# A change to a kernel

A Trainium2 kernel in Tile for eight cores. Each change is traced through the code before it is run; then its result is given, and at the end why.

## The inputs

From the reference program:

~~~python
D_MODEL = 1024
BATCH = 1
SEQ = 256
DEPTH = 1
MEM_LEN = 256
D_CONV = D_MODEL
CONV_KERNEL = 31
D_SHORT = D_MODEL
SHORT_KERNEL = 3
D_POOL = D_MODEL
POOL_WINDOWS = (2, 4, 8, 16)
N_POOL_GROUPS = 4
POOL_GROUP = D_POOL // N_POOL_GROUPS
N_BRANCHES = 3
D_IN_PROJ = 2 * D_CONV + 3 * D_SHORT + D_POOL + N_BRANCHES * D_MODEL
N_XHEADS = 4
XHEAD_DIM = D_MODEL // N_XHEADS
N_EXPERTS = 32
TOP_K = 4
D_EXPERT = D_MODEL
SWIGLU_LIMIT = 7.0
SWIGLU_ALPHA = 1.702
EXPERT_BLOCK = 128
DEEPNORM_ALPHA = float((2 * DEPTH) ** 0.25)
DEEPNORM_BETA = float((8 * DEPTH) ** -0.25)
LN_EPS = 1e-5
kernel_name = "hybrid_conv_pool_xattn_moe_deepnorm"
~~~

The reference program's inputs, by name, type and shape, before any split over the cores:

~~~text
x: bfloat16 [1, 256, 1024]
mem: bfloat16 [1, 256, 1024]
mem_ln_g: bfloat16 [1024]
mem_ln_b: bfloat16 [1024]
w_in: bfloat16 [1, 1024, 9216]
b_in: bfloat16 [1, 9216]
conv_a_w: bfloat16 [1, 31, 1024]
conv_a_b: bfloat16 [1, 1024]
ln_a_g: bfloat16 [1, 1024]
ln_a_b: bfloat16 [1, 1024]
w_a_out: bfloat16 [1, 1024, 1024]
b_a_out: bfloat16 [1, 1024]
conv_b_w: bfloat16 [1, 3, 1024]
w_b_out: bfloat16 [1, 1024, 1024]
pool_w: bfloat16 [1, 4, 256, 256]
pool_scale: bfloat16 [1, 1024]
w_mix_out: bfloat16 [1, 1024, 1024]
ln1_g: bfloat16 [1, 1024]
ln1_b: bfloat16 [1, 1024]
w_xq: bfloat16 [1, 1024, 1024]
w_xk: bfloat16 [1, 1024, 1024]
w_xv: bfloat16 [1, 1024, 1024]
w_xo: bfloat16 [1, 1024, 1024]
ln2_g: bfloat16 [1, 1024]
ln2_b: bfloat16 [1, 1024]
router_w: bfloat16 [1, 1024, 32]
router_b: bfloat16 [1, 32]
w_gu: bfloat16 [1, 32, 1024, 2048]
b_gu: bfloat16 [1, 32, 2048]
w_down: bfloat16 [1, 32, 1024, 1024]
b_down: bfloat16 [1, 32, 1024]
ln3_g: bfloat16 [1, 1024]
ln3_b: bfloat16 [1, 1024]
~~~

## The kernel

This version passes the check below. Parts that the changes do not touch are left out, as marked.

~~~python
from contextlib import ExitStack
import ml_dtypes
import numpy as np
import concourse.bass as bass
from concourse import mybir
BF = mybir.dt.bfloat16
F32 = mybir.dt.float32
HF = mybir.dt.float16
ALU = mybir.AluOpType
AF = mybir.ActivationFunctionType
# ... lines 11 to 19 stand in the diff
def input_shard_spec():
    return {
        "conv_a_w": (None, None, ALL),
        "conv_a_b": (None, ALL),
        "w_a_out": (None, None, HEAD),
        "b_a_out": (None, HEAD),
        "conv_b_w": (None, None, ALL),
        "w_b_out": (None, None, HEAD),
        "pool_w": (None, HEAD, None, None),
        "pool_scale": (None, HEAD),
        "w_mix_out": (None, HEAD, None),
        "w_xq": (None, None, HEAD),
        "w_xk": (None, None, HEAD),
        "w_xv": (None, None, HEAD),
        "w_xo": (None, HEAD, None),
        "w_gu": (None, ALL, None, None),
        "b_gu": (None, ALL, None),
        "w_down": (None, ALL, None, None),
        "b_down": (None, ALL, None),
    }
def _tables():
    p = np.arange(128)
    ident = np.eye(128)
    g4 = 0.25 * (p[:, None] % 32 == p[None, :] % 32)
    upper = p[:, None] < p[None, :]
    sel = np.zeros((128, 2, 32))
    for b in range(2):
        sel[p, b, b * 16 + p % 16] = 1.0
    selh = np.zeros((128, 32))
    selh[p, (p // 16 % 2) * 16 + p % 16] = 1.0
    iota = np.broadcast_to(np.arange(C)[None, :], (128, C))
    common = np.concatenate([ident, g4, upper, sel.reshape(128, 64), selh, iota], axis=1).astype(np.float32)
    selq = np.zeros((24, 6, 128))
    for i in range(6):
        for q in range(4):
            selq[i * 4 + q, i, q * 32:(q + 1) * 32] = 1.0
    own = np.zeros((8, 128, 64 + 16 + 128))
    for c in range(8):
        for b in range(2):
            for j in range(16):
                own[c, c * 16 + j, b * 32 + b * 16 + j] = 1.0
        w = 2 ** (c // 2 + 1)
        own[c, :, 64:80] = (np.arange(16) < w)[None, :]
        own[c, :, 80:208] = np.minimum((c % 2) * 128 + np.arange(128) + 1, w)[None, :]
    return common, selq.reshape(24, 768).astype(np.float32), own.astype(np.float32)
def kernel(tc, ins, outs):
    nc = tc.nc
    bf = ml_dtypes.bfloat16
    common_np, selq_np, own_np = _tables()
    common_d = nc.inline_tensor(common_np.astype(bf), name="common_tab")
    selq_d = nc.inline_tensor(selq_np.astype(bf), name="selq_tab")
    own_d = nc.inline_tensor(own_np.astype(bf), name="own_tab")
    NCOM = common_np.shape[1]
    pid = nc.partition_id()
    grp = pid // 2
    half = pid % 2
    groups = [list(range(8))]
    def dep(a, b):
        tc.add_manual_dep(a.ins, b.ins.name, mybir.DependencyInfo(mybir.DependencyClass.Sync, mybir.DependencyReason.DATA), reason="order")
    V, S, G, T = nc.vector, nc.scalar, nc.gpsimd, nc.tensor
    es = ExitStack()
# ... lines 81 to 91 stand in the diff
    r_x1 = shr.tile([128, 8, 128], HF, name="r_x1")
    r_att = shr.tile([128, 1024], HF, name="r_att")
    r_h = shr.tile([128, 2, 1024], HF, name="r_h")
    r_g = shr.tile([128, 2, 32], BF, name="r_g")
    r_ff = shr.tile([128, 2, 1024], BF, name="r_ff")
    recvs = [r_a, r_b, r_mix, r_x1, r_att, r_h, r_g, r_ff]
    hist = []
    def load(out, in_, chain=True):
        d = nc.sync.dma_start(out=out, in_=in_)
        if chain:
            if len(hist) >= DEPTH:
                dep(d, hist[-DEPTH])
# ... lines 104 to 110 stand in the diff
    ident = common[:, 0:128]
    upper = common[:, 256:384]
# ... lines 113 to 158 stand in the diff
        dsrc = kp(ins["w_down"][0, e])
        for n in range(4):
            for h in range(2):
                specs.append((("g", e, n, h), [128, 8, 256], gsrc[:, :, h * 1024 + n * 256:h * 1024 + n * 256 + 256]))
        for n in range(4):
            specs.append((("d", e, n), [128, 2, 1024], dsrc[:, 2 * n:2 * n + 2, :]))
    wt = {}
    def load_weights(lo, hi, pool):
        for key, shape, src in specs[lo:hi]:
# ... lines 168 to 174 stand in the diff
        tot = 0
        for o_, s_ in pairs:
            tot += cc.remote_dma_broadcast_einops(o_, s_, remote_sem=cc.sems[i], **kw)
        return tot
    pse = ExitStack()
    psf = pse.enter_context(tc.psum_pool(name="psf", bufs=1))
    def bank(tag, bufs, dt=F32, shape=None):
        return psf.tile(shape or [128, 512], dt, tag=tag, bufs=bufs, name=tag)
    def gp(dt=F32, shape=None):
# ... lines 184 to 196 stand in the diff
    nhalf = cst.tile([128, 1], F32, name="nhalf")
# ... lines 198 to 204 stand in the diff
            for b in range(2):
                T.transpose(pt[:, kk, b * 128:(b + 1) * 128], x[:, b, (2 * k2 + kk) * 128:(2 * k2 + kk + 1) * 128], ident)
        (V.tensor_copy if k2 % 2 else S.copy)(xT[:, 2 * k2:2 * k2 + 2, :], pt[:])
    ppar = gp(BF, [128, 64])
    T.transpose(ppar[:], prow[:], ident[0:64, 0:64])
    par = cst.tile([128, 64], F32, name="par")
    V.tensor_copy(par[:], ppar[:])
# ... lines 212 to 381 stand in the diff
        for r in range(2 * h, 2 * h + 2):
# ... lines 383 to 399 stand in the diff
            T.matmul(pmx[:], mT[:, oc, :], wmix[:, oc, n * 512:(n + 1) * 512], start=(oc == 0), stop=(oc == 1))
        if n:
            S.mul(s_mix[:, 512:1024], pmx[:], 0.5 / ALPHA)
# ... lines 403 to 455 stand in the diff
        T.matmul(pl[:], selq[:, i * 128:(i + 1) * 128], lnrow[:], start=True, stop=True)
        t_ = cst.tile([128, 256], BF, name=f"lnp{i}")
        S.copy(t_[:], pl[:])
        lnp.append(t_)
    pbg = gp(BF, [128, 64])
    T.transpose(pbg[:], bgr[:], ident[0:64, 0:64])
    bgu = cst.tile([128, 64], F32, name="bgu")
    V.tensor_copy(bgu[:], pbg[:])
    rw = cst.tile([128, 8, 32], F32, name="rw")
# ... lines 465 to 475 stand in the diff
    def layer_norm(ps, gi, outs_):
        eps = EPS / ALPHA ** 2
        st = act.tile([128, 6], F32, tag="lnst", name="lnst")
        V.bn_stats(st[:], ps[:])
        mv = act.tile([128, 2], F32, tag="lnmv", name="lnmv")
        V.bn_aggr(mv[:], st[:])
        V.scalar_tensor_tensor(mv[:, 1:2], mv[:, 0:1], mv[:, 0:1], mv[:, 1:2], ALU.mult, ALU.add)
        pst = bank("y", 2, F32, [128, 2])
        T.matmul(pst[:], g4f[:], mv[:], start=True, stop=True)
        m2 = act.tile([128, 2], F32, tag="lnm2", name="lnm2")
        V.tensor_copy(m2[:], pst[:])
        nv = act.tile([128, 1], F32, tag="lnnv", name="lnnv")
        V.scalar_tensor_tensor(nv[:], m2[:, 0:1], m2[:, 0:1], m2[:, 1:2], ALU.mult, ALU.subtract)
        rs = act.tile([128, 1], F32, tag="lnrs", name="lnrs")
        rstd_small(rs[:], nv[:], eps, -1.0)
        n_ = act.tile([128, 256], F32, tag="lnn", name="lnn")
        V.scalar_tensor_tensor(n_[:], ps[:], m2[:, 0:1], lnp[gi][:], ALU.subtract, ALU.mult)
        for o_ in outs_:
            V.scalar_tensor_tensor(o_, n_[:], rs[:], lnp[gi + 1][:], ALU.mult, ALU.add)
    def hilo_acc(hi, full, name):
        lo = act.tile([128, 256], HF, name=name)
        V.tensor_tensor(lo[:], full[:], hi[:], ALU.subtract)
        a_ = bank("acc", 1, F32, [128, 256])
# ... lines 499 to 504 stand in the diff
    x1 = act.tile([128, 256], F32, name="x1")
    layer_norm(acc, 0, [x1h[:], x1[:]])
    px1 = bank("y", 2, HF, [128, 2, 128])
    for j in range(2):
        T.transpose(px1[:, j, :], x1h[:, j * 128:(j + 1) * 128], identh[:])
    s_x1 = act.tile([128, 4, 2, 128], HF, name="s_x1")
    for b in range(2):
        src = px1[:].rearrange("p j (q b t) -> p b q j t", q=4, b=2)[:, b]
        dst = s_x1[:, 0, b, :].rearrange("p (q j t) -> p q j t", q=4, j=2)
# ... lines 514 to 519 stand in the diff
    for k2 in range(2):
        for eng in ((V.tensor_copy, S.copy)[k2],):
            eng(x1c[:, 4 * k2:4 * k2 + 4, :].rearrange("p k (R t) -> p k R t", R=8),
                r_x1[:, :, k2 * 64:(k2 + 1) * 64].rearrange("p R (k t) -> p k R t", k=4))
    psc = bank("y", 2, F32, [128, 256])
    for k in range(8):
        T.matmul(psc[:], x1c[:, k, :], Am[:, k, :], start=(k == 0), stop=(k == 7))
    mx = act.tile([128, 1], F32, name="mx")
    V.reduce_max(mx[:], psc[:], AX.X)
    nmx = act.tile([128, 1], F32, name="nmx")
    V.tensor_scalar(nmx[:], mx[:], -1.0, None, ALU.mult)
    pr = act.tile([128, 256], HF, name="pr")
    sm = act.tile([128, 1], F32, name="sm")
    S.activation(pr[:], psc[:], AF.Exp, bias=nmx[:], accum_out=sm[:])
    ppt = bank("conv", 1, HF, [128, 2, 128])
    for j in range(2):
        T.transpose(ppt[:, j, :], pr[:, j * 128:(j + 1) * 128], identh[:])
    prT = act.tile([128, 2, 128], HF, name="prT")
    V.tensor_copy(prT[:], ppt[:])
    sma = act.tile([128, 1], F32, name="sma")
    V.tensor_scalar(sma[:], sm[:], ALPHA, None, ALU.mult)
    rsm = act.tile([128, 1], F32, name="rsm")
    V.reciprocal(rsm[:], sma[:])
    s_att = act.tile([128, 1024], HF, name="s_att")
    for n in range(2):
        po = bank("y", 2)
        for j in range(2):
            T.matmul(po[:], prT[:, j, :], Bm[:, j, n * 512:(n + 1) * 512], start=(j == 0), stop=(j == 1))
        if n:
            S.mul(s_att[:, 512:1024], po[:], rsm[:])
        else:
            V.tensor_scalar(s_att[:, 0:512], po[:], rsm[:], None, ALU.mult)
    inc = send(4, [(r_att[:], s_att[:])], rearrange="R (S p) f -> S (R p) f")
    cc.wait_inc(cc.sems[4], inc, acquire=[r_att[:]])
    selsum_half(acc2, r_att)
    s_h = act.tile([128, 256], HF, name="s_h")
    h = act.tile([128, 256], F32, name="h")
    layer_norm(acc2, 2, [h[:], s_h[:]])
    inc_h = send(5, [(r_h[:, :, q * 256:(q + 1) * 256], s_h[q * 32:(q + 1) * 32, :]) for q in range(4)],
                 repeat="R (b p) f -> S (R p) b f", sizes={"b": 2})
    pht = bank("y", 2, F32, [128, 2, 128])
    for j in range(2):
        T.transpose(pht[:, j, :], h[:, j * 128:(j + 1) * 128], identf[:])
    hT = act.tile([128, 2, 128], F32, name="hT")
    S.copy(hT[:], pht[:])
    plg = bank("y", 2, F32, [32, 32])
# ... lines 566 to 569 left out
    V.tensor_tensor(lg[:], plg[:], rb[:], ALU.add)
# ... lines 571 to 573 left out
    V.tensor_scalar(nm8[:], t8[:, 0:1], -1.0, None, ALU.mult)
    ex = act.tile([32, 32], F32, name="ex")
    S.activation(ex[:], lg[:], AF.Exp, bias=nm8[:])
    em = act.tile([32, 32], F32, name="em")
    esum = act.tile([32, 1], F32, name="esum")
    V.scalar_tensor_tensor(em[:], lg[:], t8[:, 3:4], ex[:], ALU.is_ge, ALU.mult, accum_out=esum[:])
    er = act.tile([32, 1], F32, name="er")
    V.reciprocal(er[:], esum[:])
    s_g = act.tile([32, 32], BF, name="s_g")
    V.tensor_scalar(s_g[:], em[:], er[:], None, ALU.mult)
    inc_g = send(6, [(r_g[:], s_g[:])], repeat="R (b p) f -> S (R p) b f", sizes={"b": 2})
    hlo = act.tile([128, 256], HF, name="hlo")
    V.tensor_tensor(hlo[:], h[:], s_h[:], ALU.subtract)
    cc.wait_inc(cc.sems[6], inc_g, acquire=[r_g[:]])
    g4 = moe.tile([128, 2, 4], F32, name="g4")
    V.tensor_copy(g4[:], r_g[:, :, bass.ds(pid * 4, 4)])
    mk = moe.tile([128, 2, 4], BF, name="mk")
    V.tensor_scalar(mk[:], g4[:], 0.0, None, ALU.is_gt)
    ppos = bank("conv", 1, F32, [128, 2, 4])
    T.matmul(ppos[:, 0, :], upper, mk[:, 0, :], start=True, stop=True)
    T.matmul(ppos[:, 1, :], onesb[:], mk[:, 0, :], start=True, stop=False)
    T.matmul(ppos[:, 1, :], upper, mk[:, 1, :], start=False, stop=True)
    pos = moe.tile([128, 2, 4], F32, name="pos")
    V.tensor_scalar(pos[:], mk[:], -4096.0, 4096.0, ALU.mult, ALU.add)
    V.tensor_tensor(pos[:], pos[:], ppos[:], ALU.add)
    oh = moe.tile([128, 4, 2, C], BF, name="oh")
    gw = moe.tile([128, 4, 2, C], BF, name="gw")
    for e in range(4):
        for b in range(2):
            V.tensor_scalar(oh[:, e, b, :], iota, pos[:, b, e:e + 1], None, ALU.is_equal)
    g4b = moe.tile([128, 2, 4], BF, name="g4b")
    V.tensor_copy(g4b[:], g4[:])
    g4h = moe.tile([128, 2, 4], F32, name="g4h")
    V.tensor_scalar(g4h[:], g4[:], 0.5 / 1.0, None, ALU.mult)
    pse.close()
    with tc.psum_pool(name="psm", bufs=1, reuse_waits="tile") as pq:
        cc.wait_inc(cc.sems[5], inc_h, acquire=[r_h[:]])
        xg = moe.tile([128, 4, 8, C], HF, name="xg")
        gT = moe.tile([4, 2, 128], BF, name="gT")
        gwT = moe.tile([C, 4, 2, 128], BF, name="gwT")
        yacc = [[pq.tile([128, 512], F32, name=f"ya{b}{n}") for n in range(2)] for b in range(2)]
        def pdt(n, shape=None, dt=F32):
            return pq.tile(shape or [128, 512], dt, tag=f"pd{n}", name=f"pd{n}")
        def gather(e):
            for kh in range(2):
                pgx = pdt(kh, [128, 4, C])
                for k in range(4):
                    for b in range(2):
                        T.matmul(pgx[:, k, :], r_h[:, b, (4 * kh + k) * 128:(4 * kh + k + 1) * 128], oh[:, e, b, :], start=(b == 0), stop=(b == 1))
                (V.tensor_copy if kh else S.copy)(xg[:, e, 4 * kh:4 * kh + 4, :], pgx[:])
        def combine_prep():
            pgt = pdt(0, [4, 2, 128], BF)
            for b in range(2):
                T.transpose(pgt[:, b, :], g4b[:, b, :], ident)
            S.copy(gT[:], pgt[:])
            for e in range(4):
                for b in range(2):
                    V.tensor_scalar(gw[:, e, b, :], oh[:, e, b, :], g4h[:, b, e:e + 1], None, ALU.mult)
                pgw = pdt(1 - e % 2, [C, 2, 128], BF)
                for b in range(2):
                    T.transpose(pgw[:, b, :], gw[:, e, b, :], ident)
                S.copy(gwT[:, e], pgw[:])
# ... lines 636 to 648 stand in the diff
            for n in range(4):
                pg_ = pq.tile([128, 4, C], F32, name="pgu", bufs=2)
                for h_ in range(2):
                    for s in range(2):
                        for k in range(8):
                            T.matmul(pg_[:, h_ * 2 + s, :], wt["g", e, n, h_][:, k, s * 128:(s + 1) * 128], xg[:, e, k, :],
                                     start=(k == 0), stop=(k == 7))
                gub = moe.tile([128, 4, C], BF, name="gub", bufs=2)
                bsl = bgu[:, e * 16:(e + 1) * 16].rearrange("p (h n s) -> p n h s", h=2, n=4)[:, n]
                V.tensor_tensor(gub[:].rearrange("p (h s) c -> p h s c", h=2), pg_[:].rearrange("p (h s) c -> p h s c", h=2),
                                bsl.unsqueeze(3).to_broadcast([128, 2, 2, C]), ALU.add)
                gm = moe.tile([128, 2, C], BF, name="gm", bufs=2)
                V.tensor_scalar(gm[:], gub[:, 0:2, :], 7.0, None, ALU.min)
                tt = moe.tile([128, 2, C], BF, name="tt", bufs=2)
                S.activation(tt[:], gm[:], AF.Tanh, scale=0.851)
                um = moe.tile([128, 2, C], BF, name="um", bufs=2)
                V.tensor_scalar(um[:], gub[:, 2:4, :], 7.0, -7.0, ALU.min, ALU.max)
                ug = moe.tile([128, 2, C], BF, name="ug", bufs=2)
                V.scalar_tensor_tensor(ug[:], um[:], 1.0, gm[:], ALU.add, ALU.mult)
                V.scalar_tensor_tensor(ae[:, 2 * n:2 * n + 2, :], tt[:], 1.0, ug[:], ALU.add, ALU.mult)
                if n == 0 and e == 0:
                    combine_prep()
                if n == 2 and e < 3:
                    gather(e + 1)
            ye = moe.tile([C, 1024], BF, name="ye", bufs=2)
            pd = [pdt(n, [C, 512]) for n in range(2)]
            for k in range(8):
                for n in range(2):
                    T.matmul(pd[n][:], ae[:, k, :], wt["d", e, k // 2][:, k % 2, n * 512:(n + 1) * 512], start=(k == 0), stop=(k == 7))
            V.tensor_copy(ye[:, 0:512], pd[0][:])
            S.copy(ye[:, 512:1024], pd[1][:])
            for n in range(2):
                for b in range(2):
                    T.matmul(yacc[b][n][:], gwT[:, e, b, :], ye[:, n * 512:(n + 1) * 512], start=False, stop=(e == 3))
        s_ff = moe.tile([128, 2, 1024], BF, name="s_ff")
        for b in range(2):
            for n in range(2):
                if n:
                    S.mul(s_ff[:, b, 512:1024], yacc[b][n][:], 1.0 / ALPHA)
                else:
                    V.tensor_scalar(s_ff[:, b, 0:512], yacc[b][n][:], 1.0 / ALPHA, None, ALU.mult)
    inc = send(7, [(r_ff[:], s_ff[:])], rearrange="R (S p) b f -> S (R p) b f")
    psf = es.enter_context(tc.psum_pool(name="psl", bufs=1, reuse_waits="tile"))
    acc3 = bank("acc", 1, F32, [128, 256])
    T.matmul(acc3[:], identh[:], s_h[:], start=True, stop=False, skip_group_check=True)
    T.matmul(acc3[:], identh[:], hlo[:], start=False, stop=False, skip_group_check=True)
    cc.wait_inc(cc.sems[7], inc, acquire=[r_ff[:]])
    for q in range(4):
        for b in range(2):
            T.matmul(acc3[q * 32:(q + 1) * 32, :], sel[:, b, :], r_ff[:, b, q * 256:(q + 1) * 256], start=False, stop=(b == 1), skip_group_check=True)
    s_o = moe.tile([128, 256], BF, name="s_o")
    layer_norm(acc3, 4, [s_o[:]])
    cce.close()
    r_outv = moe.tile([128, 2, 1024], BF, name="r_out")
    with tc.collective(replica_groups=groups, shared_outs=[r_outv[:]], sems=1) as c2:
        tot = 0
        for q in range(4):
            tot += c2.remote_dma_broadcast_einops(r_outv[:, :, q * 256:(q + 1) * 256], s_o[q * 32:(q + 1) * 32, :], remote_sem=c2.sems[0],
                                                  repeat="R (b p) f -> S (R p) b f", sizes={"b": 2})
        c2.wait_inc(c2.sems[0], tot, acquire=[r_outv[:]])
    nc.sync.dma_start(out=outs[0][0].rearrange("(b p) d -> p b d", p=128), in_=r_outv[:])
    es.close()
~~~

## The check

Each version is built for the chip and then run in the instruction-level simulator with its race detector on. The run must end, and the outputs must be finite and agree with the reference within bounds. A version can fail by a data race, a semaphore race, a deadlock, NaN or inf, wrong values, a read of memory that it has not written, or a refusal by the build. The simulator fills memory that was never written with NaN and refuses most reads of bytes that still belong to an earlier tile. Tile gives a tile its slot at its first write; tiles of one tag take their slots in the order in which the code first writes them, while other ready work may be reordered; a deadlock over slots is found when the kernel is built.

## Change 1, to the kernel above

~~~diff
--- before.py
+++ after.py
@@ -11,9 +11,9 @@
 AX = mybir.AxisListType
 ALPHA = float(2 ** 0.25)
 EPS = 1e-5
-C = 96
-NA = 14
-NB = 16
+C = 80
+NR = 27
+NB = 3
 DEPTH = 3
 ALL = ("core_a", "core_b", "hbm")
 HEAD = ("core_a", "core_b")
@@ -81,11 +81,11 @@
     cst = es.enter_context(tc.sbuf_pool(name="cst", bufs=1))
     shr = es.enter_context(tc.sbuf_pool(name="shr", bufs=1))
     act = es.enter_context(tc.sbuf_pool(name="act", bufs=1))
-    ringa = es.enter_context(tc.sbuf_pool(name="ringa", bufs=NA))
-    mxs = ExitStack()
-    mxp = mxs.enter_context(tc.sbuf_pool(name="mxp", bufs=1))
-    p1s = ExitStack()
-    p1 = p1s.enter_context(tc.sbuf_pool(name="p1", bufs=1))
+    ring = es.enter_context(tc.sbuf_pool(name="ring", bufs=NR))
+    eps_ = ExitStack()
+    ep = eps_.enter_context(tc.sbuf_pool(name="ep", bufs=1, side="right"))
+    def slot(shape, dt, name):
+        return ring.tile(shape, dt, tag="w", name=name)
     r_a = shr.tile([128, 8, 128], HF, name="r_a")
     r_b = shr.tile([128, 8, 128], BF, name="r_b")
     r_mix = shr.tile([128, 1024], BF, name="r_mix")
@@ -104,7 +104,7 @@
             hist.append(d)
         return d
     kp = lambda ap: ap.rearrange("(k p) c -> p k c", p=128)
-    x = p1.tile([128, 2, 1024], BF, name="x")
+    x = slot([128, 2, 1024], BF, "x")
     load(x[:], ins["x"][0].rearrange("(b p) d -> p b d", p=128))
     common = cst.tile([128, NCOM], BF, name="common")
     nc.scalar.dma_start(out=common[:], in_=common_d[:])
@@ -113,46 +113,75 @@
     sel = common[:, 384:448].rearrange("p (b m) -> p b m", b=2)
     selh = common[:, 448:480]
     iota = common[:, 480:480 + C]
-    prow = p1.tile([64, 128], BF, name="prow")
+    prow = ep.tile([64, 128], BF, name="prow")
     V.memset(prow[:], 0.0)
-    prow2 = p1.tile([32, 128], BF, name="prow2")
+    prow2 = ep.tile([32, 128], BF, name="prow2")
     b_in_src = ins["b_in"][0].rearrange("(k r) -> k r", k=9)
     nc.scalar.dma_start(out=prow[0:5, :], in_=b_in_src[0:5, bass.ds(pid * 128, 128)])
     nc.scalar.dma_start(out=prow[13:44, :], in_=ins["conv_a_w"][0])
     nc.scalar.dma_start(out=prow[44:47, :], in_=ins["conv_b_w"][0])
     nc.scalar.dma_start(out=prow[47:48, :], in_=ins["conv_a_b"][:, :])
-    wi = p1.tile([128, 5, 8, 128], BF, name="wi")
-    wj = p1.tile([128, 4, 8, 256], BF, name="wj")
+    wi01 = slot([128, 2, 8, 128], BF, "wi01")
+    wi34 = slot([128, 2, 8, 128], BF, "wi34")
+    wi2 = slot([128, 8, 128], BF, "wi2")
+    wi = {0: wi01[:, 0], 1: wi01[:, 1], 3: wi34[:, 0], 4: wi34[:, 1], 2: wi2[:]}
+    xT = slot([128, 8, 256], BF, "xT")
     w_in_src = kp(ins["w_in"][0])
-    load(wi[:, 0], w_in_src[:, :, bass.ds(pid * 128, 128)])
-    load(wi[:, 1], w_in_src[:, :, bass.ds(pid * 128 + 1024, 128)])
+    load(wi[0], w_in_src[:, :, bass.ds(pid * 128, 128)])
+    load(wi[1], w_in_src[:, :, bass.ds(pid * 128 + 1024, 128)])
     for oc in range(2):
         load(prow[5 + 4 * oc:9 + 4 * oc, :], b_in_src[5:9, bass.ds(grp * 256 + oc * 128, 128)], chain=False)
     load(prow[48:50, :], ins["b_a_out"][0].rearrange("(k r) -> k r", k=2), chain=False)
     load(prow[50:52, :], ins["pool_scale"][0].rearrange("(k r) -> k r", k=2), chain=False)
-    load(wi[:, 3], w_in_src[:, :, bass.ds(pid * 128 + 3072, 128)])
-    load(wi[:, 4], w_in_src[:, :, bass.ds(pid * 128 + 4096, 128)])
-    load(wi[:, 2], w_in_src[:, :, bass.ds(pid * 128 + 2048, 128)])
+    load(wi[3], w_in_src[:, :, bass.ds(pid * 128 + 3072, 128)])
+    load(wi[4], w_in_src[:, :, bass.ds(pid * 128 + 4096, 128)])
+    load(wi[2], w_in_src[:, :, bass.ds(pid * 128 + 2048, 128)])
     own = cst.tile([128, 208], BF, name="own")
     load(own[:], own_d[bass.ds(pid, 1), :, :].rearrange("o p f -> (o p) f"), chain=False)
     selown = own[:, 0:64].rearrange("p (b m) -> p b m", b=2)
-    load(wj[:, 0], w_in_src[:, :, bass.ds(grp * 256 + 5120, 256)])
+    wj = [None] * 4
+    def load_wj(i):
+        wj[i] = slot([128, 8, 256], BF, "wj")
+        load(wj[i][:], w_in_src[:, :, bass.ds(grp * 256 + 5120 + i * 1024, 256)])
+    load_wj(0)
     for i, n in enumerate(["ln_a_g", "ln_a_b"]):
         load(prow2[8 * i:8 * i + 8, :], ins[n][0].rearrange("(k r) -> k r", k=8), chain=False)
     for i, n in enumerate(["mem_ln_g", "mem_ln_b"]):
         load(prow2[16 + 8 * i:24 + 8 * i, :], ins[n][:].rearrange("(k r) -> k r", k=8), chain=False)
+    mem = slot([128, 2, 1024], BF, "mem")
+    load(mem[:], ins["mem"][0].rearrange("(b p) d -> p b d", p=128))
     for i in range(1, 4):
-        load(wj[:, i], w_in_src[:, :, bass.ds(grp * 256 + 5120 + i * 1024, 256)])
-    wb = mxp.tile([128, 8, 256], BF, name="wb")
-    load(wb[:], kp(ins["w_b_out"][0]))
-    wp = mxp.tile([128, 2, 256], BF, name="wp")
+        load_wj(i)
+    wts = {}
+    def load_mat(n, shape, src):
+        wts[n] = slot(shape, BF, n)
+        load(wts[n][:], kp(src))
+        return wts[n]
+    wb = load_mat("wb", [128, 8, 256], ins["w_b_out"][0])
+    wp = ep.tile([128, 2, 256], BF, name="wp")
     load(wp[:], kp(ins["pool_w"][0, 0]))
-    wa = mxp.tile([128, 8, 256], BF, name="wa")
-    load(wa[:], kp(ins["w_a_out"][0]))
-    wmix = mxp.tile([128, 2, 1024], BF, name="wmix")
-    load(wmix[:], kp(ins["w_mix_out"][0]))
+    wk = load_mat("wk", [128, 8, 256], ins["w_xk"][0])
+    wv = load_mat("wv", [128, 8, 256], ins["w_xv"][0])
+    wa = load_mat("wa", [128, 8, 256], ins["w_a_out"][0])
+    selq = ep.tile([24, 768], BF, name="selq")
+    load(selq[:], selq_d[:], chain=False)
+    lnrow = ep.tile([24, 256], BF, name="lnrow")
+    for i, n in enumerate(["ln1_g", "ln1_b", "ln2_g", "ln2_b", "ln3_g", "ln3_b"]):
+        load(lnrow[4 * i:4 * i + 4, :], ins[n][0].rearrange("(q j) -> q j", q=4), chain=False)
+    wq = load_mat("wq", [128, 8, 256], ins["w_xq"][0])
+    wo = load_mat("wo", [128, 2, 1024], ins["w_xo"][0])
+    wmix = load_mat("wmix", [128, 2, 1024], ins["w_mix_out"][0])
+    rwb = ep.tile([128, 8, 32], BF, name="rwb")
+    load(rwb[:], kp(ins["router_w"][0]))
+    rbb = ep.tile([32, 32], BF, name="rbb")
+    load(rbb[:], ins["router_b"][0].partition_broadcast(32), chain=False)
+    bgr = ep.tile([64, 128], BF, name="bgr")
+    load(bgr[:], ins["b_gu"][0].rearrange("e (n p) -> (e n) p", p=128), chain=False)
     bdn = act.tile([4, 1024], BF, name="bdn")
     load(bdn[:], ins["b_down"][0], chain=False)
+    memn = slot([128, 2, 1024], HF, "memn")
+    memT = slot([128, 8, 256], HF, "memT")
+    wqT = slot([128, 2, 1024], BF, "wqT")
     specs = []
     for e in range(4):
         gsrc = kp(ins["w_gu"][0, e])
@@ -168,7 +197,7 @@
             t_ = pool.tile(shape, BF, tag="w", name="w")
             load(t_[:], src)
             wt[key] = t_
-    load_weights(0, 8, ringa)
+    load_weights(0, NR, ring)
     cce = ExitStack()
     cc = cce.enter_context(tc.collective(replica_groups=groups, shared_outs=[r[:] for r in recvs], sems=8))
     def send(i, pairs, **kw):
@@ -184,13 +213,13 @@
         return bank("g", 4, dt, shape)
     onesb = cst.tile([128, 128], BF, name="onesb")
     V.memset(onesb[:], 1.0)
-    wz = p1.tile([128, 512], BF, name="wz")
+    wz = ep.tile([128, 512], BF, name="wz")
     G.memset(wz[:], 0.0)
     def warm(n):
         pw_ = gp()
         for _ in range(n):
             T.matmul(pw_[:], onesb[:], wz[:], start=True, stop=True)
-    warm(8)
+    warm(16)
     identf = cst.tile([128, 128], F32, name="identf")
     identh = cst.tile([128, 128], HF, name="identh")
     g4f = cst.tile([128, 128], F32, name="g4f")
@@ -198,7 +227,6 @@
     V.memset(nhalf[:], -0.5)
     onesh = cst.tile([128, 128], HF, name="onesh")
     V.memset(onesh[:], 1.0)
-    xT = p1.tile([128, 8, 256], BF, name="xT")
     for k2 in range(4):
         pt = gp(BF, [128, 2, 256])
         for kk in range(2):
@@ -212,170 +240,141 @@
     parh = cst.tile([128, 13], F32, name="parh")
     V.tensor_scalar(parh[:], ppar[:, 0:13], 0.5, None, ALU.mult)
     col = lambda i: par[:, i:i + 1]
-    taps = p1.tile([128, 50], BF, name="taps")
+    taps = ep.tile([128, 50], BF, name="taps")
     V.tensor_scalar(taps[:, 0:31], par[:, 13:44], 0.5, None, ALU.mult)
     V.tensor_copy(taps[:, 31:34], par[:, 44:47])
-    diag = p1.tile([128, 50, 128], BF, name="diag")
+    diag = ep.tile([128, 50, 128], BF, name="diag")
     def mkdiag(eng, lo, hi):
         eng.tensor_tensor(
             diag[:, lo:hi, :],
             taps[:, lo:hi].unsqueeze(2).to_broadcast([128, hi - lo, 128]),
             ident.unsqueeze(1).to_broadcast([128, hi - lo, 128]), ALU.mult)
+    mkdiag(G, 17, 31)
     mkdiag(V, 0, 17)
-    mkdiag(G, 17, 31)
-    mkdiag(V, 31, 34)
     def proj(w, ps, rhs, n=8):
         for k in range(8):
             T.matmul(ps, w[:, k], rhs[:, k], start=(k == 0), stop=(k == 7))
         return ps
-    pa = proj(wi[:, 0], gp(F32, [128, 256])[:], xT[:])
-    a1 = p1.tile([128, 256], F32, name="a1")
+    pa = proj(wi[0], gp(F32, [128, 256])[:], xT[:])
+    a1 = ep.tile([128, 256], F32, tag="f0", name="a1")
     S.activation(a1[:], pa, AF.Identity, bias=col(0))
-    pa2 = proj(wi[:, 1], gp(F32, [128, 256])[:], xT[:])
-    t2 = p1.tile([128, 256], F32, name="t2")
+    pa2 = proj(wi[1], gp(F32, [128, 256])[:], xT[:])
+    t2 = ep.tile([128, 256], F32, tag="f1", name="t2")
     S.activation(t2[:], pa2, AF.Tanh, bias=parh[:, 1:2], scale=0.5)
-    apad = p1.tile([128, 286], HF, name="apad")
+    apad = ep.tile([128, 286], HF, name="apad")
     V.memset(apad[:, 0:30], 0.0)
     V.scalar_tensor_tensor(apad[:, 30:286], t2[:], 1.0, a1[:], ALU.add, ALU.mult)
+    mkdiag(V, 31, 34)
+    pg = proj(wi[3], gp(F32, [128, 256])[:], xT[:])
+    gc = ep.tile([128, 256], F32, name="gc")
+    S.activation(gc[:], pg, AF.Identity, bias=col(3))
+    pv = proj(wi[4], gp(F32, [128, 256])[:], xT[:])
+    upad = ep.tile([128, 258], BF, name="upad")
+    V.memset(upad[:, 0:2], 0.0)
+    V.scalar_tensor_tensor(upad[:, 2:258], pv, col(4), gc[:], ALU.add, ALU.mult)
     pc = bank("conv", 1, F32, [128, 256])
     for j in range(31):
         T.matmul(pc[:], diag[:, j, :], apad[:, j:j + 256], start=(j == 0), stop=(j == 30))
-    s_a = mxp.tile([128, 4, 256], HF, name="s_a")
+    s_a = ep.tile([128, 4, 256], HF, name="s_a")
     S.activation(s_a[:, 0, :], pc[:], AF.Identity, bias=col(47))
     V.tensor_copy(s_a[:, 1:4, :], s_a[:, 0:1, :].to_broadcast([128, 3, 256]))
     inc_a = send(0, [(r_a[:], s_a[:].rearrange("p h (b t) -> p (h b) t", b=2))], rearrange="R p S f -> S p R f")
-    pg = proj(wi[:, 3], gp(F32, [128, 256])[:], xT[:])
-    gc = p1.tile([128, 256], F32, name="gc")
-    S.activation(gc[:], pg, AF.Identity, bias=col(3))
-    pv = proj(wi[:, 4], gp(F32, [128, 256])[:], xT[:])
-    upad = p1.tile([128, 258], BF, name="upad")
-    V.memset(upad[:, 0:2], 0.0)
-    V.scalar_tensor_tensor(upad[:, 2:258], pv, col(4), gc[:], ALU.add, ALU.mult)
-    pu = bank("conv", 1, F32, [128, 256])
+    pb = proj(wi[2], gp(F32, [128, 256])[:], xT[:])
+    pu = gp(F32, [128, 256])
     for j in range(3):
         T.matmul(pu[:], diag[:, 31 + j, :], upad[:, j:j + 256], start=(j == 0), stop=(j == 2))
-    u = p1.tile([128, 256], F32, name="u")
+    u = ep.tile([128, 256], F32, tag="f0", name="u")
     S.copy(u[:], pu[:])
-    pb = proj(wi[:, 2], gp(F32, [128, 256])[:], xT[:])
-    s_b = mxp.tile([128, 4, 256], BF, name="s_b")
+    s_b = ep.tile([128, 4, 256], BF, name="s_b")
     V.scalar_tensor_tensor(s_b[:, 0, :], pb, col(2), u[:], ALU.add, ALU.mult)
     V.tensor_copy(s_b[:, 1:4, :], s_b[:, 0:1, :].to_broadcast([128, 3, 256]))
     inc_b = send(1, [(r_b[:], s_b[:].rearrange("p h (b t) -> p (h b) t", b=2))], rearrange="R p S f -> S p R f")
-    V.tensor_copy(taps[:, 34:50], own[:, 64:80])
-    mkdiag(G, 34, 50)
-    rcnt = cst.tile([128, 128], F32, name="rcnt")
-    V.reciprocal(rcnt[:], own[:, 80:208])
-    ppad = p1.tile([128, 2, 271], BF, name="ppad")
-    V.memset(ppad[:, :, 0:15], 0.0)
-    for oc in range(2):
-        pp_ = proj(wj[:, 0, :, oc * 128:(oc + 1) * 128], gp(F32, [128, 256])[:], xT[:])
-        S.activation(ppad[:, oc, 15:271], pp_, AF.Identity, bias=col(5 + 4 * oc))
-    pph = p1.tile([128, 2, 143], BF, name="pph")
-    V.tensor_copy(pph[:], ppad[:, :, bass.ds(half * 128, 143)])
-    xTh = p1.tile([128, 8, 128], BF, name="xTh")
+    V.tensor_copy(identh[:], common[:, 0:128])
+    xTh = ep.tile([128, 8, 128], BF, name="xTh")
     V.tensor_copy(xTh[:], xT[:, :, bass.ds(half * 128, 128)])
-    pw = bank("conv", 1, F32, [128, 2, 128])
-    for oc in range(2):
-        for j in range(16):
-            T.matmul(pw[:, oc, :], diag[:, 34 + j, :], pph[:, oc, 15 - j:143 - j], start=(j == 0), stop=(j == 15))
-    pm = p1.tile([128, 2, 128], F32, name="pm")
-    V.tensor_tensor(pm[:], pw[:], rcnt[:].unsqueeze(1).to_broadcast([128, 2, 128]), ALU.mult)
-    pld = mxp.tile([128, 2, 128], BF, name="pld")
-    V.tensor_tensor(pld[:], pm[:], pph[:, :, 15:143], ALU.subtract)
-    tg = []
-    for i in range(3):
-        pgt_ = gp(F32, [128, 2, 128])
-        t_ = mxp.tile([128, 2, 128], F32, name=f"tg{i}")
-        for oc in range(2):
-            proj(wj[:, 1 + i, :, oc * 128:(oc + 1) * 128], pgt_[:, oc, :], xTh[:])
-        for oc in range(2):
-            S.activation(t_[:, oc, :], pgt_[:, oc, :], AF.Tanh, bias=parh[:, 6 + i + 4 * oc:7 + i + 4 * oc], scale=0.5)
-        tg.append(t_)
-    V.tensor_copy(identh[:], common[:, 0:128])
-    G.tensor_copy(identf[:], common[:, 0:128])
-    G.tensor_copy(g4f[:], common[:, 128:256])
-    acc = bank("acc", 1, F32, [128, 256])
-    for q in range(4):
-        for b in range(2):
-            T.matmul(acc[q * 32:(q + 1) * 32, :], selown[:, b, :], x[:, b, q * 256:(q + 1) * 256], start=(b == 0), stop=False, skip_group_check=True)
     ppar2 = gp(BF, [128, 32])
     T.transpose(ppar2[:], prow2[:], ident[0:32, 0:32])
     par2 = cst.tile([128, 32], F32, name="par2")
     V.tensor_copy(par2[:], ppar2[:])
     par2h = cst.tile([128, 16], F32, name="par2h")
     V.tensor_scalar(par2h[:], ppar2[:, 0:16], 0.5, None, ALU.mult)
+    V.tensor_copy(taps[:, 34:50], own[:, 64:80])
+    mkdiag(G, 34, 50)
+    rcnt = cst.tile([128, 128], F32, name="rcnt")
+    G.tensor_copy(identf[:], common[:, 0:128])
+    G.tensor_copy(g4f[:], common[:, 128:256])
     def rstd_small(out, var, eps, scale=1.0):
         t_ = act.tile([128, 1], F32, name="rs_t", bufs=2)
         V.tensor_scalar(t_[:], var, scale, eps, ALU.mult, ALU.add)
         G.tensor_tensor(out, t_[:], nhalf[:], ALU.pow)
-    p1s.close()
-    ats = ExitStack()
-    atp = ats.enter_context(tc.sbuf_pool(name="atp", bufs=1, reuse_waits="tile"))
-    selq = atp.tile([24, 768], BF, name="selq")
-    load(selq[:], selq_d[:], chain=False)
-    lnrow = atp.tile([24, 256], BF, name="lnrow")
-    for i, n in enumerate(["ln1_g", "ln1_b", "ln2_g", "ln2_b", "ln3_g", "ln3_b"]):
-        load(lnrow[4 * i:4 * i + 4, :], ins[n][0].rearrange("(q j) -> q j", q=4), chain=False)
-    mem = atp.tile([128, 2, 1024], BF, name="mem")
-    load(mem[:], ins["mem"][0].rearrange("(b p) d -> p b d", p=128))
-    wk = atp.tile([128, 8, 256], BF, name="wk")
-    wq = atp.tile([128, 8, 256], BF, name="wq")
-    wv = atp.tile([128, 8, 256], BF, name="wv")
-    wo = atp.tile([128, 2, 1024], BF, name="wo")
-    for t_, n in ((wk, "w_xk"), (wq, "w_xq"), (wv, "w_xv"), (wo, "w_xo")):
-        load(t_[:], kp(ins[n][0]))
-    rwb = atp.tile([128, 8, 32], BF, name="rwb")
-    load(rwb[:], kp(ins["router_w"][0]))
-    rbb = atp.tile([32, 32], BF, name="rbb")
-    load(rbb[:], ins["router_b"][0].partition_broadcast(32), chain=False)
-    bgr = atp.tile([64, 128], BF, name="bgr")
-    load(bgr[:], ins["b_gu"][0].rearrange("e (n p) -> (e n) p", p=128), chain=False)
-    load_weights(8, NA, ringa)
-    cc.wait_inc(cc.sems[1], inc_b, acquire=[r_b[:]])
-    pyc = bank("y", 2, F32, [128, 2, 128])
+    for b in range(2):
+        mst = ep.tile([128, 2, 6], F32, name="mst", bufs=2)
+        for i in range(2):
+            V.bn_stats(mst[:, i, :], mem[:, b, i * 512:(i + 1) * 512])
+        mmv = ep.tile([128, 2], F32, name="mmv", bufs=2)
+        V.bn_aggr(mmv[:], mst[:].rearrange("p a b -> p (a b)"))
+        mrs = ep.tile([128, 1], F32, name="mrs", bufs=2)
+        rstd_small(mrs[:], mmv[:, 1:2], EPS)
+        V.tensor_scalar(memn[:, b], mem[:, b], mmv[:, 0:1], mrs[:], ALU.subtract, ALU.mult)
+    V.reciprocal(rcnt[:], own[:, 80:208])
+    tg = []
+    def gate(i):
+        pgt_ = gp(F32, [128, 2, 128])
+        t_ = ep.tile([128, 2, 128], F32, name=f"tg{i}")
+        for oc in range(2):
+            proj(wj[1 + i][:, :, oc * 128:(oc + 1) * 128], pgt_[:, oc, :], xTh[:])
+        for oc in range(2):
+            S.activation(t_[:, oc, :], pgt_[:, oc, :], AF.Tanh, bias=parh[:, 6 + i + 4 * oc:7 + i + 4 * oc], scale=0.5)
+        tg.append(t_)
+    ppad = ep.tile([128, 2, 271], BF, name="ppad")
+    V.memset(ppad[:, :, 0:15], 0.0)
     for oc in range(2):
-        for k in range(2):
-            T.matmul(pyc[:, oc, :], wp[:, k, oc * 128:(oc + 1) * 128], pld[:, k, :], start=(k == 0), stop=(k == 1))
-    yc = mxp.tile([128, 2, 128], F32, name="yc")
-    for oc in range(2):
-        S.mul(yc[:, oc, :], pyc[:, oc, :], col(50 + oc))
-    mc = mxp.tile([128, 2, 128], F32, name="mc")
-    V.scalar_tensor_tensor(mc[:], tg[2][:], 1.0, yc[:], ALU.add, ALU.mult)
-    pyb = bank("y", 2, F32, [128, 2, 128])
-    for oc in range(2):
-        for r in range(8):
-            T.matmul(pyb[:, oc, :], wb[:, r, oc * 128:(oc + 1) * 128], r_b[:, r, :], start=(r == 0), stop=(r == 7))
-    mb = mxp.tile([128, 2, 128], F32, name="mb")
-    V.scalar_tensor_tensor(mb[:], tg[1][:], 1.0, pyb[:], ALU.add, ALU.mult)
-    mbc = mxp.tile([128, 2, 128], F32, name="mbc")
-    V.tensor_tensor(mbc[:], mb[:], mc[:], ALU.add)
+        pp_ = proj(wj[0][:, :, oc * 128:(oc + 1) * 128], gp(F32, [128, 256])[:], xT[:])
+        S.activation(ppad[:, oc, 15:271], pp_, AF.Identity, bias=col(5 + 4 * oc))
+    pph = ep.tile([128, 2, 143], BF, name="pph")
+    V.tensor_copy(pph[:], ppad[:, :, bass.ds(half * 128, 143)])
+    def mem_T(k2):
+        pt = gp(HF, [128, 2, 256])
+        for kk in range(2):
+            for b in range(2):
+                T.transpose(pt[:, kk, b * 128:(b + 1) * 128], memn[:, b, (2 * k2 + kk) * 128:(2 * k2 + kk + 1) * 128], identh[:])
+        for kk in range(2):
+            k = 2 * k2 + kk
+            S.activation(memT[:, k, :], pt[:, kk, :], AF.Identity, bias=par2[:, 24 + k:25 + k], scale=par2[:, 16 + k:17 + k])
+    gate(0)
+    gate(1)
     cc.wait_inc(cc.sems[0], inc_a, acquire=[r_a[:]])
     psm = bank("y", 2, F32, [128, 128])
     for r in range(8):
         T.matmul(psm[:], onesh[:], r_a[:, r, :], start=(r == 0), stop=(r == 7))
-    mu = mxp.tile([128, 128], HF, name="mu")
+    mu = ep.tile([128, 128], HF, name="mu")
     V.tensor_scalar(mu[:], psm[:], 1.0 / 1024, None, ALU.mult)
-    dv = mxp.tile([128, 8, 128], HF, name="dv")
-    sq = mxp.tile([128, 8, 128], BF, name="sq")
+    dv = ep.tile([128, 8, 128], HF, name="dv")
+    sq = ep.tile([128, 8, 128], BF, tag="sq", name="sq")
     pvr = bank("y", 2, F32, [128, 1])
     for h in range(2):
         hs = slice(4 * h, 4 * h + 4)
         V.tensor_tensor(dv[:, hs], r_a[:, hs], mu[:].unsqueeze(1).to_broadcast([128, 4, 128]), ALU.subtract)
         S.activation(sq[:, hs], dv[:, hs], AF.Square)
-        for r in range(4 * h, 4 * h + 4):
-            T.matmul(pvr[:], sq[:, r, :], onesb[:, 0:1], start=(r == 0), stop=(r == 7))
-    rsa = mxp.tile([128, 1], F32, name="rsa")
+    gate(2)
+    for r in range(8):
+        T.matmul(pvr[:], sq[:, r, :], onesb[:, 0:1], start=(r == 0), stop=(r == 7))
+    rsa = ep.tile([128, 1], F32, name="rsa")
     rstd_small(rsa[:], pvr[:], EPS, 1.0 / 1024)
-    dgr = mxp.tile([128, 128], HF, name="dgr")
+    dgr = ep.tile([128, 128], HF, name="dgr")
     V.tensor_scalar(dgr[:], identh[:], rsa[:], None, ALU.mult)
+    pw = bank("conv", 1, F32, [128, 2, 128])
+    for oc in range(2):
+        for j in range(16):
+            T.matmul(pw[:, oc, :], diag[:, 34 + j, :], pph[:, oc, 15 - j:143 - j], start=(j == 0), stop=(j == 15))
     prb = bank("y", 2, F32, [128, 128])
     T.matmul(prb[:], onesh[:], dgr[:], start=True, stop=True)
-    rst = mxp.tile([128, 128], HF, name="rst")
+    rst = ep.tile([128, 128], HF, name="rst")
     V.tensor_copy(rst[:], prb[:])
-    zz = mxp.tile([128, 8, 128], HF, name="zz")
-    th = mxp.tile([128, 8, 128], HF, name="th")
-    sl = mxp.tile([128, 8, 128], HF, name="sl")
-    pya = bank("y", 2, F32, [128, 2, 128])
+    pld = ep.tile([128, 2, 128], BF, name="pld")
+    zz = ep.tile([128, 8, 128], HF, name="zz")
+    th = ep.tile([128, 8, 128], HF, name="th")
+    sl = th
     for h in range(4):
         hs = slice(2 * h, 2 * h + 2)
         V.tensor_tensor(dv[:, hs], dv[:, hs], rst[:].unsqueeze(1).to_broadcast([128, 2, 128]), ALU.mult)
@@ -383,17 +382,48 @@
             S.activation(th[:, r, :], dv[:, r, :], AF.Tanh, scale=par2h[:, r:r + 1], bias=par2h[:, 8 + r:9 + r])
             V.tensor_scalar(zz[:, r, :], dv[:, r, :], par2[:, r:r + 1], par2[:, 8 + r:9 + r], ALU.mult, ALU.add)
         V.scalar_tensor_tensor(sl[:, hs], th[:, hs], 1.0, zz[:, hs], ALU.add, ALU.mult)
+    pm = ep.tile([128, 2, 128], F32, tag="f1", name="pm")
+    V.tensor_tensor(pm[:], pw[:], rcnt[:].unsqueeze(1).to_broadcast([128, 2, 128]), ALU.mult)
+    V.tensor_tensor(pld[:], pm[:], pph[:, :, 15:143], ALU.subtract)
+    cc.wait_inc(cc.sems[1], inc_b, acquire=[r_b[:]])
+    pyb = bank("y", 2, F32, [128, 2, 128])
+    for oc in range(2):
+        for r in range(8):
+            T.matmul(pyb[:, oc, :], wb[:, r, oc * 128:(oc + 1) * 128], r_b[:, r, :], start=(r == 0), stop=(r == 7))
+    for k2 in range(4):
+        mem_T(k2)
+    pyc = bank("y", 2, F32, [128, 2, 128])
+    for oc in range(2):
+        for k in range(2):
+            T.matmul(pyc[:, oc, :], wp[:, k, oc * 128:(oc + 1) * 128], pld[:, k, :], start=(k == 0), stop=(k == 1))
+    mb = ep.tile([128, 2, 128], F32, tag="m0", name="mb")
+    V.scalar_tensor_tensor(mb[:], tg[1][:], 1.0, pyb[:], ALU.add, ALU.mult)
+    yc = ep.tile([128, 2, 128], F32, tag="m1", name="yc")
+    for oc in range(2):
+        V.tensor_scalar(yc[:, oc, :], pyc[:, oc, :], col(50 + oc), None, ALU.mult)
+    mc = ep.tile([128, 2, 128], F32, tag="m2", name="mc")
+    V.scalar_tensor_tensor(mc[:], tg[2][:], 1.0, yc[:], ALU.add, ALU.mult)
+    mbc = ep.tile([128, 2, 128], F32, tag="m1", name="mbc")
+    V.tensor_tensor(mbc[:], mb[:], mc[:], ALU.add)
+    pya = bank("y", 2, F32, [128, 2, 128])
     for oc in range(2):
         for r in range(8):
             T.matmul(pya[:, oc, :], wa[:, r, oc * 128:(oc + 1) * 128], sl[:, r, :], start=(r == 0), stop=(r == 7))
-    ya = mxp.tile([128, 2, 128], F32, name="ya")
+    ya = ep.tile([128, 2, 128], F32, tag="m0", name="ya")
     for oc in range(2):
         V.tensor_scalar(ya[:, oc, :], pya[:, oc, :], 0.5, col(48 + oc), ALU.mult, ALU.add)
-    ma = mxp.tile([128, 2, 128], F32, name="ma")
+    ma = ep.tile([128, 2, 128], F32, tag="m2", name="ma")
     V.scalar_tensor_tensor(ma[:], tg[0][:], 1.0, ya[:], ALU.add, ALU.mult)
-    mT = mxp.tile([128, 2, 128], BF, name="mT")
+    mT = ep.tile([128, 2, 128], BF, name="mT")
     V.tensor_tensor(mT[:], ma[:], mbc[:], ALU.add)
-    s_mix = mxp.tile([128, 1024], BF, name="s_mix")
+    kT = ep.tile([128, 2, 256], HF, name="kT")
+    vT = ep.tile([128, 2, 256], HF, name="vT")
+    def kv(w_, d_, sc):
+        for kc in range(2):
+            pk = proj(w_[:, :, kc * 128:(kc + 1) * 128], gp(F32, [128, 256])[:], memT[:])
+            S.mul(d_[:, kc, :], pk, sc)
+    kv(wk, kT, 1.0 / 16)
+    s_mix = ep.tile([128, 1024], BF, name="s_mix")
     for n in range(2):
         pmx = bank("y", 2)
         for oc in range(2):
@@ -403,53 +433,17 @@
         else:
             V.tensor_scalar(s_mix[:, 0:512], pmx[:], 0.5 / ALPHA, None, ALU.mult)
     inc_mix = send(2, [(r_mix[:], s_mix[:])], rearrange="R (S p) f -> S (R p) f")
-    memn = atp.tile([128, 2, 1024], HF, name="memn")
-    for b in range(2):
-        mst = atp.tile([128, 2, 6], F32, name="mst", bufs=2)
-        for i in range(2):
-            V.bn_stats(mst[:, i, :], mem[:, b, i * 512:(i + 1) * 512])
-        mmv = atp.tile([128, 2], F32, name="mmv", bufs=2)
-        V.bn_aggr(mmv[:], mst[:].rearrange("p a b -> p (a b)"))
-        mrs = atp.tile([128, 1], F32, name="mrs", bufs=2)
-        rstd_small(mrs[:], mmv[:, 1:2], EPS)
-        V.tensor_scalar(memn[:, b], mem[:, b], mmv[:, 0:1], mrs[:], ALU.subtract, ALU.mult)
-    memT = atp.tile([128, 8, 256], HF, name="memT")
-    for k2 in range(4):
-        pt = gp(HF, [128, 2, 256])
-        for kk in range(2):
-            for b in range(2):
-                T.transpose(pt[:, kk, b * 128:(b + 1) * 128], memn[:, b, (2 * k2 + kk) * 128:(2 * k2 + kk + 1) * 128], identh[:])
-        for kk in range(2):
-            k = 2 * k2 + kk
-            S.activation(memT[:, k, :], pt[:, kk, :], AF.Identity, bias=par2[:, 24 + k:25 + k], scale=par2[:, 16 + k:17 + k])
-    kT = atp.tile([128, 2, 256], HF, name="kT")
-    vT = atp.tile([128, 2, 256], HF, name="vT")
-    for w_, d_, sc in ((wk, kT, 1.0 / 16), (wv, vT, 1.0)):
-        for kc in range(2):
-            pk = proj(w_[:, :, kc * 128:(kc + 1) * 128], gp(F32, [128, 256])[:], memT[:])
-            S.mul(d_[:, kc, :], pk, sc)
-    wqT = atp.tile([128, 2, 1024], BF, name="wqT")
+    acc = bank("acc", 1, F32, [128, 256])
+    for q in range(4):
+        for b in range(2):
+            T.matmul(acc[q * 32:(q + 1) * 32, :], selown[:, b, :], x[:, b, q * 256:(q + 1) * 256], start=(b == 0), stop=False, skip_group_check=True)
+    kv(wv, vT, 1.0)
     for kc in range(2):
         for k2 in range(2):
             pt = gp(BF, [128, 4, 128])
             for kk in range(4):
                 T.transpose(pt[:, kk, :], wq[:, 4 * k2 + kk, kc * 128:(kc + 1) * 128], ident)
             (S.copy if k2 else V.tensor_copy)(wqT[:, kc, k2 * 512:(k2 + 1) * 512], pt[:].rearrange("p a b -> p (a b)"))
-    Am = act.tile([128, 8, 256], HF, name="Am")
-    for k2 in range(4):
-        pA = gp(F32, [128, 2, 256])
-        for kk in range(2):
-            k = 2 * k2 + kk
-            for kc in range(2):
-                T.matmul(pA[:, kk, :], wqT[:, kc, k * 128:(k + 1) * 128], kT[:, kc, :], start=(kc == 0), stop=(kc == 1))
-        (S.copy if k2 % 2 else V.tensor_copy)(Am[:, 2 * k2:2 * k2 + 2, :], pA[:])
-    Bm = act.tile([128, 2, 1024], HF, name="Bm")
-    for mc_ in range(2):
-        for n in range(2):
-            pB = gp()
-            for kc in range(2):
-                T.matmul(pB[:], vT[:, kc, mc_ * 128:(mc_ + 1) * 128], wo[:, kc, n * 512:(n + 1) * 512], start=(kc == 0), stop=(kc == 1))
-            (S.copy if n else V.tensor_copy)(Bm[:, mc_, n * 512:(n + 1) * 512], pB[:])
     lnp = []
     for i in range(6):
         pl = gp(F32, [128, 256])
@@ -465,11 +459,6 @@
     G.tensor_copy(rw[:], rwb[:])
     rb = cst.tile([32, 32], F32, name="rb")
     G.tensor_copy(rb[:], rbb[:])
-    ats.close()
-    mxs.close()
-    moe = es.enter_context(tc.sbuf_pool(name="moe", bufs=1, reuse_waits="tile"))
-    ringb = es.enter_context(tc.sbuf_pool(name="ringb", bufs=NB, reuse_waits="tile"))
-    load_weights(NA, NA + NB, ringb)
     def selsum_half(ps, src):
         for q in range(4):
             T.matmul(ps[q * 32:(q + 1) * 32, :], selh, src[:, q * 256:(q + 1) * 256], start=False, stop=True, skip_group_check=True)
@@ -499,6 +488,14 @@
         T.matmul(a_[:], identh[:], hi[:], start=True, stop=False, skip_group_check=True)
         T.matmul(a_[:], identh[:], lo[:], start=False, stop=False, skip_group_check=True)
         return a_
+    Am = act.tile([128, 8, 256], HF, name="Am")
+    for k2 in range(4):
+        pA = gp(F32, [128, 2, 256])
+        for kk in range(2):
+            k = 2 * k2 + kk
+            for kc in range(2):
+                T.matmul(pA[:, kk, :], wqT[:, kc, k * 128:(k + 1) * 128], kT[:, kc, :], start=(kc == 0), stop=(kc == 1))
+        (S.copy if k2 % 2 else V.tensor_copy)(Am[:, 2 * k2:2 * k2 + 2, :], pA[:])
     cc.wait_inc(cc.sems[2], inc_mix, acquire=[r_mix[:]])
     selsum_half(acc, r_mix)
     x1h = act.tile([128, 256], HF, name="x1h")
@@ -514,6 +511,18 @@
         V.tensor_copy(dst, src)
     V.tensor_copy(s_x1[:, 1:4], s_x1[:, 0:1].to_broadcast([128, 3, 2, 128]))
     inc = send(3, [(r_x1[:], s_x1[:].rearrange("p h b f -> p (h b) f"))], rearrange="R p S f -> S p R f")
+    Bm = act.tile([128, 2, 1024], HF, name="Bm")
+    for mc_ in range(2):
+        for n in range(2):
+            pB = gp()
+            for kc in range(2):
+                T.matmul(pB[:], vT[:, kc, mc_ * 128:(mc_ + 1) * 128], wo[:, kc, n * 512:(n + 1) * 512], start=(kc == 0), stop=(kc == 1))
+            (S.copy if n else V.tensor_copy)(Bm[:, mc_, n * 512:(n + 1) * 512], pB[:])
+    eps_.close()
+    moe = es.enter_context(tc.sbuf_pool(name="moe", bufs=1, side="right", reuse_waits="tile"))
+    ringb = es.enter_context(tc.sbuf_pool(name="ringb", bufs=NB, side="right", reuse_waits="tile"))
+    load_weights(NR, NR + NB, ringb)
+    load_weights(NR + NB, 48, ring)
     acc2 = hilo_acc(x1h, x1, "x1l")
     cc.wait_inc(cc.sems[3], inc, acquire=[r_x1[:]])
     x1c = act.tile([128, 8, 128], HF, name="x1c")
@@ -636,13 +645,6 @@
             for b in range(2):
                 for n in range(2):
                     T.matmul(yacc[b][n][:], gT[:, b, :], bdn[:, n * 512:(n + 1) * 512], start=True, stop=False)
-        ring_next = [(ringa, NA), (ringb, NB)]
-        done_at = NA + NB
-        while done_at < 48:
-            pool, n_ = ring_next[0]
-            load_weights(done_at, min(48, done_at + n_), pool)
-            done_at += n_
-            ring_next.reverse()
         gather(0)
         for e in range(4):
             ae = moe.tile([128, 8, C], BF, name="ae", bufs=2)
~~~

### Trace

1. The diff, in order.
- Constants: C goes from 96 to 80; NA and NB go out; NR = 27, NB = 3.
- Pools: ringa, mxp and p1 become `ring` (27 buffers) and a right-side `ep`. `slot(...)` takes every tile from `ring` with tag "w".
- Loads: x, wi01, wi34, wi2, xT, wj, mem, wb, wk, wv, wa, wq, wo, wmix, memn, memT, wqT become ring tiles. The small rows move to `ep`.
- `load_weights(0, NR, ring)` replaces eight loads into ringa.
- Warm-up doubles; wz moves to `ep`; the old xT tile goes.
- Conv, short conv, pooling, gates, memory norm, k/v and the mix are reordered; ep tags f0, f1, m0, m1, m2 and `sl = th` share bytes.
- `ats` and `mxs` go; Am and Bm move later; `eps_` closes after Bm; moe and ringb open on the right side.
- Weights 27..29 go to ringb and 30..47 to ring; the `ring_next` loop goes.

2. C = 80. `iota = common[:, 480:480 + C]` and `_tables` both use C. xg, oh, gw and gwT take C too, and transposing [128, C] gives C partitions, 80. `pdt(kh, [128, 4, C])` is 320 fp32, 1280 B, inside a bank. A token at position 80 or above gets no one-hot column; 256 tokens × 4 / 32 experts averages 32 per expert. The largest load is not in the code, so a small risk of wrong values stays.

3. Sharing in `ep`. f0: u is written after `V.scalar_tensor_tensor(apad...)` has read a1, in code order, and the slot waits for that read. f1: pm follows t2 likewise. m0 holds mb, then ya; mb's last reader is mbc, written earlier. m1 holds yc, then mbc; mc reads yc before mbc. m2 holds mc, then ma; mbc reads mc before ma. `sl = th` writes each element over the one it reads in the same instruction, same addresses, same dtype. All close.

4. PSUM. Tags are g 4, y 2, conv 1, acc 1: eight banks. y goes psm, pvr, prb, pyb, pyc, pya, pmx. prb needs psm released, and mu reads psm earlier. pyb needs pvr released, and `rstd_small(rsa[:], pvr[:]...)` reads it on VectorE, with GpSimd seeing only SBUF. conv goes pc, pw; pc is read into s_a first. `pu` now lies in g, read by `S.copy(u...)`. acc is opened by its x matmuls after the mix send, then `selsum_half(acc, r_mix)` follows. Nothing crosses here.

5. Space, in bytes per partition, printed tiles only.
- cst about 8824.
- shr 5 × 2048 + 2 × 4096 + 128 = 18560.
- act about 24120.
- ring 27 × 4096 = 110592.
- Left sum about 162096.
- ep: small rows and wp 4416; wz, taps and diag about 13924; f0, f1, apad, gc, upad 4160; s_a, s_b, xTh 6144; tg, ppad, pph 4728; mu, dv, sq, dgr, rst, pld 5376; zz, th 4096; m0..m2 3072; mT, kT, vT, s_mix 4608; statistics about 124. Sum about 50648.
- Total about 212744, against 208 KiB = 212992, which the Trainium skill's SBUF page gives as approximate. The margin is a few hundred bytes before any padding, and some tiles sit on lines left out. Whether all pools are counted in full at once cannot be seen, so a refusal for space is possible but not shown.

6. Ring slots. Are 27 slots enough for the order of first writes? `slot()` only makes the tile; the slot comes at the first write. Written by loads, in code order: x 1, wi01 2, wi34 3, wi2 4, wj0 5, mem 6, wj1..3 7 to 9, wb 10, wk 11, wv 12, wa 13, wq 14, wo 15, wmix 16. xT, memn, memT and wqT are made among these but not written there.

7. Next in code order comes `load_weights(0, NR, ring)`: `t_ = pool.tile(shape, BF, tag="w", name="w")`, then `load(t_[:], src)`, same pool and same tag. Weights 0..10 take slots 17 to 27. Weight 11 finds all 27 taken and needs one of the sixteen (or an earlier weight) released. Weights 11..26 need sixteen releases.

8. xT's first write is `(V.tensor_copy if k2 % 2 else S.copy)(xT[:, 2 * k2:2 * k2 + 2, :], pt[:])`, after the weight loads in the code. As tag "w" is first written in code order, xT gets a slot only after weight 26 has one. Does any holder release without xT?
- wi01, wi34, wi2, wj0..3: read by `proj(..., xT[:])` or xTh, a copy of xT. They wait for xT.
- wb: waits for r_b, whose sender s_b needs pb from xT.
- wa: read against sl, which derives from r_a, so from apad and xT.
- wmix: reads mT, which needs the gates.
- mem: its last reader writes `memn[:, b]`, itself a later ring tile.
- wk, wv: read against memT, later still.
- wo: needs vT, from memT.
- wq: its transposes feed wqT, later in the ring; their g banks also come after banks that need xT.
- Weights 0..10: read in the expert part, after everything above.

9. x needs a second look. Its readers are the transposes into pt and the acc matmuls with selown. Neither names a ring tile as destination. pw_ plus four pt tiles use the four g slots, pw_ being released after its warm matmuls, so all transposes could run, and the acc matmuls, ready once own lands, might be moved ahead. That would free at most x's slot, for weight 11. Weight 12 then still finds no release, and weights 13..26 and xT stand behind it.

10. Could the early `xT = slot(...)` reserve a slot, as its place before the weights suggests? That would give 20 tiles plus seven weights, exactly 27, and the remaining twenty loads would wait for compute that can run. But a tile gets its slot at its first write, so the count in step 7 stands. The cycle is: weight 12 (or 11) waits for a release; the release waits for xT; xT waits for the weights ahead of it in the tag.

11. The tail: `load_weights(NR + NB, 48, ring)` asks for 18 further slots, freed by experts 0 and 1, whose weights are 0..23, in use order. ringb holds 27..29. moe and ringb fit where `ep` stood: ringb 12288 B plus the moe tiles stay below ep's 50 KiB. These close, though execution would not reach them.

12. Weighing. The slot cycle follows from the code order and holds on any reordering of other work, since at most one slot is freed early. Space is tight but not shown to overflow; the capacity of 80 matters only in a run. The forecast is a deadlock over the ring's slots, found at the build.

Verdict before the run: it deadlocks (chance of passing: 6 in 100).

### Result

The version was refused by the build.

~~~text
ValueError: Not enough space for pool "ep" with 49.6875 kb per partition, max_allocated=0 in MemoryType.SB. There was 49.125 kb per partition left
Pool allocated at kernel.py:97
~~~

## Trying a fix

The build refuses pool `ep`: it needs 49.6875 KB per partition and 49.125 KB is left, so 576 bytes are missing. Beside it stand cst, shr, act and 27 ring buffers of 4096 bytes. The change moved `wz` into `ep` with 1024 bytes of its own, although its last reader, the warm-up, comes before `a1`. A repair must free 576 bytes. Giving `wz` the tag f0, whose tiles `a1` and `u` also take 1024 bytes, frees 1024 and keeps all 27 buffers. Behind this refusal stands the slot cycle of steps 7 and 8: weights 11 to 26 are first written before `xT`. Sixteen loaded tiles and the four computed ones leave seven slots, so only seven weights may precede `wqT`.

~~~diff
--- before.py
+++ after.py
@@ -198,5 +198,5 @@
             load(t_[:], src)
             wt[key] = t_
-    load_weights(0, NR, ring)
+    load_weights(0, 7, ring)
     cce = ExitStack()
     cc = cce.enter_context(tc.collective(replica_groups=groups, shared_outs=[r[:] for r in recvs], sems=8))
@@ -214,5 +214,5 @@
     onesb = cst.tile([128, 128], BF, name="onesb")
     V.memset(onesb[:], 1.0)
-    wz = ep.tile([128, 512], BF, name="wz")
+    wz = ep.tile([128, 512], BF, tag="f0", name="wz")
     G.memset(wz[:], 0.0)
     def warm(n):
@@ -445,4 +445,5 @@
                 T.transpose(pt[:, kk, :], wq[:, 4 * k2 + kk, kc * 128:(kc + 1) * 128], ident)
             (S.copy if k2 else V.tensor_copy)(wqT[:, kc, k2 * 512:(k2 + 1) * 512], pt[:].rearrange("p a b -> p (a b)"))
+    load_weights(7, NR, ring)
     lnp = []
     for i in range(6):
~~~

`ep` falls to 48.6875 KB, under 49.125. The first 27 ring tiles are the sixteen loads, weights 0 to 6, xT, memn, memT and wqT. The other twenty weights take the slots of the twenty non-weight tiles, whose last readers need no later weight; Am and Bm free the last two. moe with ringb comes to about 42 KB and fits. Risks left are the capacity of 80 and a fault that the refusal hid. Chance of passing: 80 in 100.

The patched version passed the check.

The run confirms that the patched version passes the simulator check; it was not run on a chip. The patch cures the refusal and keeps all 27 buffers. Moving the loads was tested only together with the `wz` tag, so its need is unproven. "so only seven weights may precede `wqT`" is false: ten leave `xT` a slot, and spent `wi` tiles then free more. The move therefore gives up more than the slot rule asks: by this count weights 7 to 9 could have stayed among the early loads, though no run tried that order.

## Why change 1 failed

Pools open together share one SBUF space; `side="right"` adds none. Each tile takes a multiple of 32 bytes per partition. Before the change, `p1s.close()` freed `p1`, `wz` with it, before `atp` opened, and the early ring had 14 buffers. The slot cycle has its own rule: one tag gets slots in the order of first writes. `xT`, then in `p1`, needed no slot of the weights.

On a chip. The build refuses this version, so no program exists and nothing reaches a chip.

The trace in hindsight. Step 5 went wrong. It reached 212744 of 212992 and closed with "a refusal for space is possible but not shown", having noted the margin "before any padding". It never applied the rounding. `mst`, `mmv`, `mrs`, `rsa`, `taps`, `apad`, `upad`, `ppad` and `pph` each round up; together this adds 232 bytes, giving 50880 rather than 50648, exactly the figure refused. The rounded left side from printed lines is cst 8864, shr 18560, act 24320 and ring 110592, or 162336. The sum, 213216, passes the limit of about 212,800 by about 400 even without the tiles on left-out lines. Its act figure of 24120 has room for `lg`, `t8` and `nm8`, so "printed tiles only" was inexact.

Step 12 then ranked the slot cycle first and the space as merely tight. By the rule of first writes the cycle of steps 6 to 8 holds, but no run met it: the first message came before it, and the patched version changed the order of the loads. The tail that step 11 counted is in the patched version too, which passed.

To carry over. When a change regroups the SBUF pools and the raw sum comes within a few hundred bytes of the limit, round every tile up to a multiple of 32 bytes per partition and add up all pools open at once, both sides together, before ranking any scheduling fault.
